# A change to a kernel

A Trainium2 kernel in raw Bass. Each change is traced through the code before it is run; then its result is given, and at the end why.

## The inputs

From the reference program:

~~~python
D_MODEL = 1024
BATCH = 1
SEQ = 512
DEPTH = 2
RET_HEADS = 4
RET_DK = 128
RET_DV = 256
RET_CHUNK = 128
SWA_Q_HEADS = 16
SWA_KV_HEADS = 2
SWA_HEAD_DIM = 64
WINDOW = 128
SWA_BLOCK = 128
D_FF = 2816
ROPE_THETA = 10000.0
NORM_EPS = 1e-6
MAX_POS_OFFSET = 1024
N_MOD = 9
RET_QK_WIDTH = RET_HEADS * RET_DK
RET_V_WIDTH = RET_HEADS * RET_DV
SWA_Q_WIDTH = SWA_Q_HEADS * SWA_HEAD_DIM
SWA_KV_WIDTH = SWA_KV_HEADS * SWA_HEAD_DIM
IN_SPLITS = (RET_QK_WIDTH, RET_QK_WIDTH, RET_V_WIDTH, RET_V_WIDTH, SWA_Q_WIDTH, SWA_KV_WIDTH, SWA_KV_WIDTH, D_MODEL, D_MODEL)
IN_COLS = sum(IN_SPLITS)
kernel_name = 'hybrid_retention_swa_macaron_adaln'
_drawn_inputs = setup_inputs
def setup_inputs(seed: int = 0) -> dict:
    key = jax.random.key(seed)
    ks = jax.random.split(key, 20)
    f32 = jnp.float32
    def dense(k, shape, fan_in, mult=1.0):
        return jax.random.normal(k, shape, f32) * (mult * fan_in ** -0.5)
    def gains(k, shape):
        return 1.0 + 0.05 * jax.random.normal(k, shape, f32)
    x = jax.random.normal(ks[0], (BATCH, SEQ, D_MODEL), f32)
    c = jax.random.normal(ks[1], (BATCH, D_MODEL), f32)
    offset = jax.random.randint(ks[2], (BATCH, 1), 0, MAX_POS_OFFSET, dtype=jnp.int32)
    positions = (offset + jnp.arange(SEQ, dtype=jnp.int32)[None, :]).astype(jnp.int32)
    return {
        'x': x,
        'c': c,
        'positions': positions,
        'norm_ffn1': gains(ks[3], (DEPTH, D_MODEL)),
        'norm_mix': gains(ks[4], (DEPTH, D_MODEL)),
        'norm_ffn2': gains(ks[5], (DEPTH, D_MODEL)),
        'final_norm': gains(ks[6], (D_MODEL,)),
        'w_ada': dense(ks[7], (DEPTH, D_MODEL, N_MOD * D_MODEL), D_MODEL, 0.5),
        'b_ada': 0.02 * jax.random.normal(ks[8], (DEPTH, N_MOD * D_MODEL), f32),
        'ffn1_w_up': dense(ks[9], (DEPTH, D_MODEL, 2 * D_FF), D_MODEL),
        'ffn1_w_down': dense(ks[10], (DEPTH, D_FF, D_MODEL), D_FF),
        'ffn2_w_up': dense(ks[11], (DEPTH, D_MODEL, 2 * D_FF), D_MODEL),
        'ffn2_w_down': dense(ks[12], (DEPTH, D_FF, D_MODEL), D_FF),
        'w_in': dense(ks[13], (DEPTH, D_MODEL, IN_COLS), D_MODEL),
        'sinks': jax.random.normal(ks[14], (DEPTH, SWA_Q_HEADS), f32),
        'w_branch_ret': dense(ks[15], (DEPTH, RET_V_WIDTH, D_MODEL), RET_V_WIDTH),
        'w_branch_swa': dense(ks[16], (DEPTH, SWA_Q_WIDTH, D_MODEL), SWA_Q_WIDTH),
        'w_out': dense(ks[17], (DEPTH, D_MODEL, D_MODEL), D_MODEL),
    }
def setup_inputs(seed=0):
    import zlib
    import numpy as np
    out = dict(_drawn_inputs(seed))
    spreads = {}
    factors = {'norm_ffn1': 5.276, 'norm_mix': 3.673, 'norm_ffn2': 5.129, 'sinks': 38.052}
    for name, (base, spread) in spreads.items():
        noise = np.random.default_rng([zlib.crc32(name.encode()), seed]).standard_normal(out[name].shape)
        drawn = base * np.exp(spread * noise) if base else spread * noise
        out[name] = jnp.asarray(drawn.astype(out[name].dtype))
    for name, factor in factors.items():
        out[name] = (out[name] * factor).astype(out[name].dtype)
    return out
~~~

## The kernel

This version passes the check below. Parts that the changes do not touch are left out, as marked.

~~~python
import numpy as np
import concourse.bass as bass
from concourse import mybir
from contextlib import ExitStack, contextmanager
D, T, DEPTH, P = 1024, 512, 2, 128
FF = 2816
KT = D // P
TT = T // P
FT = FF // P
HALF = FT // 2
RH, DV = 4, 256
QH, HD = 16, 64
EPS = 1e-6
MOD_TILES = 9 * KT
RQ, RK, RG, SQ, SK, SV, GR, GS = 0, 4, 16, 24, 32, 33, 34, 42
RV_COL = 1024
UP_UNIT, DOWN_UNIT = KT * P, HALF * P
HALF_PAIRS = HALF + KT // 2
FFN_PAIRS = 2 * HALF_PAIRS
V_PAIRS = 4
KV_PAIR = FFN_PAIRS
# ... lines 22 to 27 left out
LAYER_PAIRS = FFN2 + FFN_PAIRS
UNGATED = V_PAIRS
# ... lines 30 to 37 stand in the diff
LAYER_SIDES = 1 + 6 * RH
ADDED = KT - 2
H_IN_A = 2 * KT - HALF
LAYER_SHIFTS = 10
LAYER_USED = 2 + (KT - 1) + 2
LAG, SPREAD_AT = 3, 2
# ... lines 44 to 55 left out
K_ID, K_COL = 0, P
K_FOLD = K_COL + 8
K_DECAY = K_FOLD + P
K_MASK = K_DECAY + RH * T
# ... lines 60 to 64 left out
    for col, half in ((0, 64), (2, 32)):
# ... lines 66 to 77 left out
    for half in range(2):
# ... lines 79 to 83 left out
def decoder(nc, x, c, positions, norm_ffn1, norm_mix, norm_ffn2, final_norm, w_ada, b_ada,
            ffn1_w_up, ffn1_w_down, ffn2_w_up, ffn2_w_down, w_in, sinks, w_branch_ret,
            w_branch_swa, w_out, consts, out):
    F, R, I32 = mybir.dt.float32, mybir.dt.float32r, mybir.dt.int32
    ACT, ALU, AX = mybir.ActivationFunctionType, mybir.AluOpType, mybir.AxisListType
    ctx = ExitStack()
    with ctx:
        def sb(name, shape, dtype):
            return ctx.enter_context(nc.sbuf_tensor("sb_" + name, shape, dtype))
        def sem(name):
            return ctx.enter_context(nc.semaphore(name))
        XV = sb("x_or_values", [P, KT, T], F)
        Hhi, Hlo = sb("h_hi", [P, KT, T], R), sb("h_lo", [P, KT, T], R)
        Ahi, Alo = sb("a_hi", [P, 2 * KT, T], R), sb("a_lo", [P, 2 * KT, T], R)
# ... lines 98 to 100 left out
        K = sb("consts", [P, K_ALL], F)
# ... lines 102 to 106 left out
        mod = sb("mod", [P, MOD_TILES], F)
        gain = sb("gain", [P, KT], F)
        half_gate = sb("half_gate", [P, KT], F)
# ... lines 110 to 115 stand in the diff
        squares = view(0, 1024).rearrange("p (s t) -> p s t", s=2)
        square_sum = view(1024, T)
        merged_ret = view(0, 4096).rearrange("p (k t) -> p k t", t=T)
        ada_raw = [view(at, 1024).rearrange("p (k c) -> p k c", c=256) for at in (4096, 5120)]
        ada_acc = view(6144, 256)
# ... lines 121 to 127 stand in the diff
        side, work = view(6400, 512), view(6912, 512)
        tbuf = [view(7424 + 512 * s, 512) for s in range(3)]
        xtok = view(0, 4096).rearrange("p (t d) -> p t d", d=D)
        vec_rows = view(6400, 384).rearrange("p (a c) -> p a c", c=P)
        out_tok = view(0, 4096).rearrange("p (t d) -> p t d", d=D)
        first_raw = [view(at, D) for at in (4096, 5120, 8448)] + [K[:, K_DECAY + D * n:K_DECAY + D * (n + 1)] for n in range(3)] + [
            view(9472, D), view(10496, D), angle_tables[:, 0:D]]
        kept = [[view(D * (2 * p + s), D) if p + s < 2 else angle_tables[:, D:2 * D] for s in range(2)] for p in range(2)]
# ... lines 136 to 147 left out
        ident, ones = K[:, K_ID:K_ID + P], K[:, K_COL + 4:K_COL + 5]
# ... lines 149 to 156 left out
        pA = [ctx.enter_context(nc.psum_tensor(f"ps_proj{s}", [P, T], F)) for s in range(2)]
        pM = ctx.enter_context(nc.psum_tensor("ps_mid", [P, 4, T], F))
        pO = ctx.enter_context(nc.psum_tensor("ps_o", [P, T], F))
        pS = ctx.enter_context(nc.psum_tensor("ps_small", [P, T], F))
        last_banks = [pA[0], pA[1], pO, pS]
        pC, pU = pM[:, 3, :], pM[:, 2, 0:4]
        pair_banks = [pA, [pM[:, 0, :], pM[:, 1, :]], [pM[:, 2, :], pM[:, 3, :]]]
        first_sums = [pS[:, 16:18], pO[:, 0:2]]
        x_spill = nc.dram_tensor("x_spill", [P, KT * T], F, kind="Internal").ap()
        const_in, vec_in, tables_in = sem("const_in"), sem("vec_in"), sem("tables_in")
        x_in, kept_in = [sem(f"x_in{t}") for t in range(TT)], [[sem(f"kept_in{p}{s}") for s in range(2)] for p in range(2)]
# ... lines 168 to 170 left out
        bank_free = [sem("bank_free0"), sem("bank_free1")]
        first_in = [sem(f"first_in{n}") for n in range(2 * KT)]
        first_used, first_step, scale_sum, shift_sum_done, scale_col, scale_mod, first_col, first_mod = (
            sem(n) for n in ("first_used", "first_step", "scale_sum", "shift_sum_done", "scale_col", "scale_mod", "first_col", "first_mod"))
# ... lines 175 to 177 left out
        ada_fold, mod_done = sem("ada_fold"), sem("mod_done")
# ... lines 179 to 181 left out
        sq_ready, sq_used, ss_ready, rstd_ready, rb_ready = sem("sq_ready"), sem("sq_used"), sem("ss_ready"), sem("rstd_ready"), sem("rb_ready")
        gain_ready, gx_hi, gx_lo, h_used = sem("gain_ready"), sem("gx_hi"), sem("gx_lo"), sem("h_used")
        shift_read, shift_made, shift_ps, shift_cols, scaled = sem("shift_read"), sem("shift_made"), sem("shift_ps"), sem("shift_cols"), sem("scaled")
        row_ready = sem("row_ready")
        key_biased, sv_biased, sv_ps = sem("key_biased"), sem("sv_biased"), sem("sv_ps")
        t_ready, split_hi, split_lo = sem("t_ready"), sem("split_hi"), sem("split_lo")
        act_hi, act_lo = sem("act_hi"), sem("act_lo")
# ... lines 189 to 197 left out
        z_ready, y_first, y_last, o_first, o_last, stored = (sem(n) for n in ("z_ready", "y_first", "y_last", "o_first", "o_last", "stored"))
        carrier = {"sp": sem("sp_carrier"), "pool": sem("pool_carrier"), "dve": sem("dve_carrier")}
# ... lines 200 to 210 left out
            def mark(self, ins):
                ins.then_inc(self.sem, 1)
                self.n += 1
                self.made += 1
            def wait(self):
                self.eng.wait_ge(self.sem, self.base + self.n)
            @contextmanager
            def loop(self, first, end, each):
                start, made = self.base + self.n, self.made
                with self.eng.Fori(first, end) as i:
                    self.base, self.n = start + (i - first) * each, 0
                    yield i
                    assert self.made - made == each, self.made - made
                self.made = made + (end - first) * each
                self.base, self.n = start + (end - first) * each, 0
        def pair_no(l, off):
            return l * LAYER_PAIRS + off
        def gated_no(l, off):
            return l * LAYER_GATED + (off if off < V0 else off - UNGATED)
        def job_no(l, q):
            return l * JOBS + q - FIRST_JOBS
        def fold_no(l, n):
            return FOLDS * l + n
        GATE_FOLD, MIX_FOLD, REST_FOLD, NEXT_FOLD = 0, 1, 2, 3
# ... lines 235 to 238 left out
        FFN = (("ffn1", 0), ("ffn2", FFN2))
# ... lines 240 to 276 left out
        def _(sp):
# ... lines 278 to 282 left out
                    sp.sem_inc(carrier["sp"], 1)
                    sp.wait_ge(shift_read, shifts + s + 1)
                if carried:
                    sp.sem_inc(carrier["sp"], 1)
# ... lines 287 to 290 left out
                def up(i, b, carried=False, shifts=None):
                    for s in range(2):
                        load(b, s, up_v[f][l, s, HALF * half + i], carried=carried, shifts=shifts)
# ... lines 294 to 306 left out
            def first_block(n):
                at = D if n < KT else 0
# ... lines 309 to 312 left out
            for n in range(2 * KT):
# ... lines 314 to 320 left out
                if n == KT + TT - 1:
                    for s in range(2):
# ... lines 323 to 333 stand in the diff
            with sp.Fori(0, DEPTH) as l:
                with sp.If(l > 0):
# ... lines 336 to 361 left out
                for first, end in ((0, 4), (4, KT)):
# ... lines 363 to 365 left out
                    if first == 0:
                        sp.wait_ge(split_lo, LAYER_SPLITS * l + NORM_SPLIT["ffn2"])
                        sp.wait_ge(x_out, 16 * (l + 1))
                        sp.dma_start(XV[:, :, :].rearrange("p k t -> p (k t)"), x_spill).then_inc(x_back, 16)
                with sp.Fori(0, KT // 2) as j:
                    for s in range(2):
                        load(pair_no(l, OUT0) + j, s, sq_v["out"][l, 2 * j + s])
# ... lines 373 to 382 stand in the diff
            pool.wait_ge(const_in, 16 * 2)
# ... lines 384 to 389 stand in the diff
            pool.wait_ge(ang_done_r, 1)
            angles(pool, st, 2, cos_s[:, :], sin_s[:, :], angle_tmp).then_inc(ang_done_s, 1)
            def add_squares(no, k):
                pool.wait_ge(sq_ready, KT * no + k + 1)
# ... lines 394 to 397 left out
            def shift_products(l, name, b, p, ready, value, between=lambda: None):
# ... lines 399 to 403 left out
                for s in range(2):
# ... lines 405 to 411 left out
                    shift = mod[:, MOD_COL[name]:MOD_COL[name] + KT].unsqueeze(2).broadcast_to([P, KT, P])
                    pool.tensor_tensor(shift_tmp.rearrange("p (k c) -> p k c", c=P), raw[s][:, 0:UP_UNIT].rearrange("p (k c) -> p k c", c=P),
                                       shift, ALU.mult).then_inc(shift_read, 1)
                    pool.wait_ge(shift_read, no + 1)
                    pool.sem_inc(carrier["pool"], 1)
                    for n in (UP_UNIT // 2, UP_UNIT // 4):
                        st.mark(pool.tensor_tensor(shift_tmp[:, 0:n], shift_tmp[:, 0:n], shift_tmp[:, n:2 * n], ALU.add))
                        st.wait()
                        pool.sem_inc(carrier["pool"], 1)
                    pool.tensor_tensor(acc, shift_tmp[:, 0:P], shift_tmp[:, P:2 * P], ALU.add).then_inc(shift_made, 1)
            with st.loop(0, DEPTH, LAYER_SHIFTS * 2) as l:
                for k in range(1, ADDED):
                    add_squares(3 * l + 1, k)
                shift_products(l, "mix", pair_no(l, KV_PAIR), 0, mod_done, fold_no(l, MIX_FOLD) + 2,
                               lambda: add_squares(3 * l + 1, ADDED))
                pool.wait_ge(ss_ready, 3 * l + 2)
                pool.sem_inc(carrier["pool"], 1)
# ... lines 429 to 468 left out
        def _(act):
# ... lines 470 to 496 left out
            def load_job(l, q):
                for s in range(2):
                    act.wait_ge(ada_used, 2 * job_no(l, q) + s + 1)
                    act.dma_start(ada_raw[s], ada_v[l, q, s]).then_inc(ada_in[s], 16)
            def load_next_layers_job(l, n):
                with act.If(l < DEPTH - 1):
                    next_l = nc.s_assert_within(l + 1, 1, DEPTH - 1, skip_runtime_bounds_check_because="the last layer does not come here")
                    for s in range(2):
                        act.wait_ge(ada_used, 2 * job_no(l, JOBS + n) + s + 1)
                        act.dma_start(ada_raw[s], ada_v[next_l, n, s]).then_inc(ada_in[s], 16)
# ... lines 507 to 527 left out
                def gate(p):
                    act.wait_ge(scaled, 4 * l + 2 * f + p + 1)
                    act.wait_ge(bank_free[1], g0 + p + 1)
                    act.activation(side, work, ACT.Silu, bias=shift_col[:, 2 * p:2 * p + 1]).then_inc(bank_free[0], 1)
                def rest(p):
                    act.wait_ge(bank_free[1], g0 + p + 2)
                    act.activation(Ahi[:, p, :], work, ACT.Copy).then_inc(act_hi, 1)
# ... lines 535 to 555 left out
            def ffn(l, f):
                name, first = FFN[f]
                for half in range(2):
# ... lines 559 to 561 left out
                    def up(i, n_next, load=None, split_first=True):
# ... lines 563 to 572 left out
                        act.activation(Ahi[:, i, :], work, ACT.Copy).then_inc(act_hi, 1)
                    if half == 0:
                        if f:
                            first_pairs(l, f, lambda: None)
# ... lines 577 to 593 stand in the diff
                        end = half == 1 and isinstance(j, int) and j > 0
                        for s in range(2):
# ... lines 596 to 599 left out
                            if half == 1:
                                square(3 * l + (3 if f else 1), 2 * j + s, s, bank_free[s], g0 + HALF + j + 2)
                                in_next_layer(act, l, f, lambda: scaled_hi(3 * l + (3 if f else 1), 2 * j + s))
                                if f:
# ... lines 604 to 610 stand in the diff
                    down(KT // 2 - 1, UP_UNIT, None if half else next_job)
# ... lines 612 to 654 left out
            def first_layers_pairs():
# ... lines 656 to 667 stand in the diff
                act.wait_ge(rb_ready, 1)
# ... lines 669 to 690 stand in the diff
                b = pair_no(l, KV_PAIR)
# ... lines 692 to 748 left out
                    def gate(s):
                        act.wait_ge(unit_done, 2 * (b + 2) + s + 3)
                        act.wait_ge(rope_done, rope0 + 4 + 1)
                        if s:
                            act.wait_ge(bank_free[0], g + 2 + 2)
                        act.activation(side, pA[s][:, :], ACT.Tanh, scale=0.5).then_inc(swapped, 1)
# ... lines 755 to 814 left out
        def _(dve):
            st = Steps(dve, dve_step)
            dve.sem_inc(lo_ready, 2)
            for s in range(2):
                dve.sem_inc(bank_free[s], 1)
            for own in (rope_done, mod_done, o_done, act_lo, mg_lo):
# ... lines 821 to 827 stand in the diff
                dve.tensor_tensor(Wlo[s][:, 0:n], raw[s][:, 0:n], Whi[s][:, 0:n].bitcast(F), ALU.subtract).then_inc(lo_ready, 1)
            def ada_sum_job(l, q, slot):
                no = job_no(l, q)
                for k in range(KT):
# ... lines 832 to 836 left out
                    else:
                        ins = dve.scalar_tensor_tensor(ada_acc, ada_raw[s][:, k % 4, :], col, ada_acc, ALU.mult, ALU.add)
# ... lines 839 to 849 left out
            def ada_store(fold, q, n, bias):
                dve.wait_ge(ada_fold, fold + 1)
                for a in range(4):
                    rows = slice(32 * a, 32 * (a + 1))
                    last = dve.tensor_tensor(mod[rows, 2 * q:2 * (q + n)], pC[rows, 0:8 * n].rearrange("p (x a) -> p x a", a=4)[:, :, a],
                                             vcols[rows, bass.ds(64 + bias, 2 * n)], ALU.add)
                last.then_inc(mod_done, 1)
# ... lines 857 to 901 left out
                def gate(p):
                    dve.wait_ge(unit_done, 2 * (b0 + p) + 3)
                    dve.wait_ge(act_lo, a0 + p + 1)
                    dve.tensor_tensor(work, pair_banks[p][0][:, :], rstd_row, ALU.mult).then_inc(scaled, 1)
                def value(p):
                    dve.wait_ge(unit_done, 2 * (b0 + p) + 4)
                    dve.wait_ge(bank_free[0], g0 + p + 2)
                    dve.wait_ge(shift_cols, shift_no(l, name) // 2 + p + 1)
                    st.mark(dve.tensor_tensor(work, pair_banks[p][1][:, :], rstd_row, ALU.mult))
                    st.wait()
                    dve.scalar_tensor_tensor(work, work, shift_col[:, 2 * p + 1:2 * p + 2], side, ALU.add, ALU.mult).then_inc(bank_free[1], 1)
                def rest(p):
                    dve.wait_ge(act_hi, a0 + p + 1)
                    dve.tensor_tensor(Alo[:, p, :], work, Ahi[:, p, :].bitcast(F), ALU.subtract).then_inc(act_lo, 1)
# ... lines 916 to 961 left out
            def ffn(l, f):
                name, first = FFN[f]
                for half in range(2):
# ... lines 965 to 980 left out
                    def own_job(n):
                        n = HALF_JOBS * half + n
                        ada_sum_job(l, FIRST_JOBS + n, n)
                    def next_layers_job(n):
                        with dve.If(l < DEPTH - 1):
                            ada_sum_job(l, JOBS + n, n)
                    if half == 0:
                        if f:
                            first_pairs(l, f)
                        else:
                            with dve.If(l > 0):
# ... lines 992 to 1019 stand in the diff
                    def down(j, n_next):
                        first, end = half == 1 and isinstance(j, int) and j == 0, half == 1 and isinstance(j, int) and j > 0
                        no = 3 * l + (3 if f else 1)
                        for s in range(2):
# ... lines 1024 to 1028 left out
                            if first and s == 0:
# ... lines 1030 to 1033 left out
                                else:
                                    with dve.If(l < DEPTH - 1):
                                        dve.wait_ge(mod_done, fold_no(l, NEXT_FOLD) + 2)
                                        gain_of(next_layer(l), "ffn1", no)
# ... lines 1038 to 1052 stand in the diff
                first = dve.tensor_tensor(work, ps[:, :], cos[:, :], ALU.mult)
                if s is None:
                    st.mark(first)
                else:
                    first.then_inc(bank_free[s], 1)
# ... lines 1058 to 1093 left out
            def first_sum(n, acc, tile, done):
# ... lines 1095 to 1098 left out
                else:
                    dve.wait_ge(first_step, n)
                    ins = dve.scalar_tensor_tensor(acc, tile, col, acc, ALU.mult, ALU.add)
# ... lines 1102 to 1105 left out
            def first_columns(rows, n, at, bank, done, col):
                dve.wait_ge(first_used, done)
                diag = first_diag[:, 0:n * P].rearrange("p (m c) -> p m c", c=P)
                st.mark(dve.tensor_tensor(diag, rows.rearrange("p (m c) -> p m c", c=P), ident.unsqueeze(1).broadcast_to([P, n, P]), ALU.mult))
                st.wait()
                st.mark(dve.reduce_sum(first_red[:, 0:n], diag, AX.X))
                st.wait()
                dve.tensor_tensor(mod[:, at:at + n], first_red[:, 0:n], vcols[:, 64 + at:64 + at + n], ALU.add)
                dve.wait_ge(col, 1)
                return dve.tensor_tensor(mod[:, at + n:at + KT], bank[:, 0:KT - n], vcols[:, 64 + at + n:64 + at + KT], ALU.add)
# ... lines 1116 to 1129 left out
                if k == TT - 1:
                    split_weights(0, 1, UP_UNIT)
# ... lines 1132 to 1139 stand in the diff
            for k in range(3, KT):
                shift_block(k)
            def first_layers_pairs():
                def tile(k):
# ... lines 1144 to 1164 stand in the diff
                tile(1)
                split_weights(2, 0, UP_UNIT)
                dve.wait_ge(first_col, 1)
                dve.tensor_tensor(mod[:, 0:KT], pS[:, 0:KT], vcols[:, 64:64 + KT], ALU.add).then_inc(first_mod, 1)
                dve.wait_ge(first_mod, 1)
# ... lines 1170 to 1179 left out
                lo(4)
                tile(7)
# ... lines 1182 to 1203 stand in the diff
            st.wait()
            dve.sem_inc(dve_step, FIRST_PAIR_STEPS)
            with st.loop(0, DEPTH, LAYER_STEPS) as l:
# ... lines 1207 to 1209 left out
                    norm_tile(l, "mix", k)
# ... lines 1211 to 1217 left out
                dve.wait_ge(rb_ready, 4 * l + NORM_NO["mix"] + 1)
                tile(0)
                copy_shifts(l, "mix", 0)
                tile(1)
# ... lines 1222 to 1229 stand in the diff
                tile(3)
                lo(2)
# ... lines 1232 to 1390 left out
        def _(pe):
# ... lines 1392 to 1412 left out
            for k in range(TT, KT):
                if k == KT - 2:
                    pe.wait_ge(vec_in, 16 * (5 + DEPTH))
                    pe.transpose(pS[:, 0:64], vec_rows[0:64, 0, :], ident[0:64, 0:64])
                    for n in range(DEPTH):
                        last = pe.transpose(pS[:, 64 + MOD_TILES * n:64 + MOD_TILES * (n + 1)], vec_rows[0:MOD_TILES, 1 + n, :],
# ... lines 1419 to 1426 stand in the diff
                        pe.wait_ge(sq_ready, KT * no + KT)
# ... lines 1428 to 1434 stand in the diff
                pe.matmul(bank, Whi[s][:, w], lo, start=False, stop=False)
                return pe.matmul(bank, Wlo[s][:, w], hi, start=False, stop=last)
            def h_tile(k):
# ... lines 1438 to 1443 left out
            def unit(b, g, s, tiles, at=0, n=KT, waits={}, used=(), after={}, bank=None, freed=None):
                start_unit(b, g if freed is None else freed, s)
                bank = pA[s][:, :] if bank is None else bank
                for k in range(n):
                    if k in waits:
                        pe.wait_ge(*waits[k])
                    last = product(bank, s, k, *tiles(at + k), k == 0, k == n - 1)
                    if k in used:
                        last.then_inc(h_used, 1)
                    if k in after:
                        after[k]()
                last.then_inc(unit_done, 1)
            def shift_sums(l, name, p):
                pe.wait_ge(shift_made, shift_no(l, name) + 2 * p + 2)
# ... lines 1458 to 1473 stand in the diff
                pe.matmul(pC[:, 0:8 * n], fold_rows, ada_part[:, 8 * slot:8 * (slot + n)], start=True, stop=True).then_inc(ada_fold, 1)
            def spread_rstd(no, bank, at):
# ... lines 1476 to 1480 left out
            def first_columns(bank, n, acc):
                for m in range(n):
                    last = pe.matmul(bank[:, m:m + 1], acc[:, P * m:P * (m + 1)], ones, start=True, stop=True)
                return last
# ... lines 1485 to 1495 stand in the diff
                pe.wait_ge(scale_sum, 1)
                first_columns(pS[:, 240:240 + KT - SCALE_PE], KT - SCALE_PE, scale_acc).then_inc(scale_col, 1)
                idle(pair_banks[1][0], 3)
# ... lines 1499 to 1515 stand in the diff
                        pe.wait_ge(split_lo, k + 1)
                        last = product(pair_banks[2][0], 0, k, *tile(k), k == 0, k == KT - 1)
                        if k == KT - 1:
                            last.then_inc(unit_done, 1)
                    if k == LAG:
# ... lines 1521 to 1533 stand in the diff
                for half in range(2):
                    b0, g0 = pair_no(l, first + half * HALF_PAIRS), gated_no(l, first + half * HALF_PAIRS)
                    a0 = FT * (2 * l + f) + HALF * half
                    q0 = FIRST_JOBS + HALF_JOBS * half
# ... lines 1538 to 1560 left out
                    def down(j, between=lambda: None):
                        for s in range(2):
                            unit(b0 + HALF + j, g0 + HALF + j, s, a_tile, 0, HALF,
                                 {0: (act_lo, a0 + HALF), HALF - 1: (act_lo, a0 + HALF + 1)})
                            if s == 0:
# ... lines 1566 to 1577 stand in the diff
                            down(j)
# ... lines 1579 to 1598 left out
            def swa_values(no, half):
                for n in range(2):
                    blk = 2 * half + n
                    for kt in range(0 if blk else 1, 2):
                        for a in range(2):
                            at = T * a + 256 * n + P * kt
                            last = pe.matmul(pO[HD * a:HD * (a + 1), P * blk:P * (blk + 1)], sv_cur[:, blk - 1 + kt, :],
                                             probs_t[:, at:at + P], start=(kt == (0 if blk else 1)), stop=(kt == 1))
# ... lines 1607 to 1615 stand in the diff
                    if j == 4:
# ... lines 1617 to 1620 left out
                    pe.wait_ge(lo_ready, 2 * b + s + 3)
# ... lines 1622 to 1629 stand in the diff
                                pe.wait_ge(split_lo, LAYER_SPLITS * l + NORM_SPLIT["mix"] + k + 1)
# ... lines 1631 to 1744 left out
                ffn(l, 1)
# ... lines 1746 to 1758 stand in the diff
                if n == TT - 1:
                    pe.wait_ge(rstd_ready, 4 * DEPTH + 1)
# ... lines 1761 to 1778 left out
~~~

## The check

Each version is built for the chip and then run in the instruction-level simulator with its race detector on. The run must end, and the outputs must be finite and agree with the reference within bounds. A version can fail by a data race, a semaphore race, a deadlock, NaN or inf, wrong values, a read of memory that it has not written, or a refusal by the build. The simulator fills memory that was never written with NaN and refuses most reads of bytes that still belong to an earlier tile. The race detector takes semaphore waits and drains, with what follows from them, as order. Queue order serves between TensorE's matmuls and transposes, except in the row-tile case below; on another engine it does not order a compute instruction's write after an earlier compute instruction's read, whatever the distance. It also counts as data races, when nothing orders them, two engines on one PSUM bank and 32-partition quadrant, reads included; two matmuls from different row tiles of one tiling mode into one bank and quadrant; and two Pool instructions in which different Q7 cores both read or both write the same 16 partitions, the cores being counted from each operand's start partition. A wait on an engine's compute instruction covers its earlier compute instructions. Most reads of SBUF or PSUM bytes last written under another tensor's name are refused, padding included.

## Change 1, to the kernel above

~~~diff
--- before.py
+++ after.py
@@ -30,8 +30,8 @@
 LAYER_GATED = LAYER_PAIRS - UNGATED
 JOBS, FIRST_JOBS = 36, 8
 SCALE_PE, FIRST_BUFS = 4, 9
-HALF_JOBS = (JOBS - FIRST_JOBS) // 2
-GATE_JOBS, MIX_JOBS = HALF - 2, HALF + 4
+HALF_JOBS = HALF + KT // 2 - 2
+GATE_JOBS, MIX_JOBS = HALF - 3, HALF + 5
 FOLDS = 4
 LAYER_SPLITS = 4 * KT
 LAYER_ROPES = 1 + 4 * RH
@@ -110,6 +110,7 @@
         sink = sb("sinks", [P, DEPTH * QH], F)
         sm = sb("small", [P, 128], F)
         scratch = sb("scratch", [P, 12544], F)
+        ada_part = sb("ada_part", [P, 8 * (JOBS - FIRST_JOBS)], F)
         ret_last = sb("ret_last", [P, 2 * P], F)
         def view(at, n):
             return scratch[:, at:at + n]
@@ -121,7 +122,6 @@
         scale_acc, shift_sum = view(6912, (KT - SCALE_PE) * P), view(11520, D)
         first_diag, first_red = view(6400, SCALE_PE * P), view(7936, KT)
         ada_turned = view(8960, 256)
-        ada_part = view(9216, 8 * 28)
         shift_tmp = view(9472, 1024)
         shift_acc = [view(10496 + P * n, P) for n in range(4)]
         rstd_row = view(3584, 512)
@@ -323,11 +323,13 @@
                         load(1, s, up_v[0][0, s, 1])
             sp.wait_ge(xt_ps, 2 * TT)
             sp.wait_ge(ssq_done, TT)
-            for p in range(2):
+            def keep(p):
                 for s in range(2):
                     sp.dma_start(kept[p][s].rearrange("p (k c) -> p k c", c=P), up_v[0][0, s, p]).then_inc(kept_in[p][s], 16)
+            keep(0)
             for s in range(2):
                 load(2, s, up_v[0][0, s, 2])
+            keep(1)
             sp.wait_ge(first_step, 2 * KT - 1)
             sp.wait_ge(first_used, KT)
             tables()
@@ -373,10 +375,10 @@
                 ffn_loads(l, 1, 0)
                 ffn_loads(l, 1, 1)
             for n in range(TT):
-                sp.wait_ge(o_first, n + 1)
-                sp.wait_ge(o_last, n + 1)
-                sp.dma_start(out[0].rearrange("(t p) d -> p t d", p=P)[:, n, :], out_tok[:, n, :]).then_inc(stored, 16)
-            sp.wait_ge(stored, 16 * TT)
+                for done, at in ((o_first, 0), (o_last, T)):
+                    sp.wait_ge(done, n + 1)
+                    sp.dma_start(out[0, P * n:P * (n + 1), at:at + T], out_tok[:, n, at:at + T]).then_inc(stored, 16)
+            sp.wait_ge(stored, 16 * 2 * TT)
         @block.gpsimd
         def _(pool):
             st = Steps(pool, pool_step)
@@ -384,6 +386,22 @@
             pool.wait_ge(vec_in, 16 * (5 + DEPTH))
             pool.tensor_copy(pos_f[:, :], pos_i[:, :]).then_inc(pos_done, 1)
             pool.wait_ge(pos_done, 1)
+            pool.wait_ge(split_lo, KT)
+            pool.sem_inc(carrier["pool"], 1)
+            for s in range(2):
+                pool.wait_ge(kept_in[1][s], 16)
+                pool.sem_inc(carrier["pool"], 1)
+                shift = mod[:, 0:KT].unsqueeze(2).broadcast_to([P, KT, P])
+                st.mark(pool.tensor_tensor(shift_tmp.rearrange("p (k c) -> p k c", c=P), kept[1][s].rearrange("p (k c) -> p k c", c=P), shift, ALU.mult))
+                st.wait()
+                pool.sem_inc(carrier["pool"], 1)
+                for n in (UP_UNIT // 2, UP_UNIT // 4):
+                    st.mark(pool.tensor_tensor(shift_tmp[:, 0:n], shift_tmp[:, 0:n], shift_tmp[:, n:2 * n], ALU.add))
+                    st.wait()
+                    pool.sem_inc(carrier["pool"], 1)
+                pool.tensor_tensor(shift_acc[2 + s], shift_tmp[:, 0:P], shift_tmp[:, P:2 * P], ALU.add).then_inc(shift_made, 1)
+                pool.wait_ge(shift_made, 3 + s)
+                pool.sem_inc(carrier["pool"], 1)
             pool.wait_ge(unit_done, 2 * HALF + 3)
             angle_tmp = pos_i[:, :].bitcast(F)
             angles(pool, st, 0, cos_r[:, :], sin_r[:, :], angle_tmp).then_inc(ang_done_r, 1)
@@ -577,17 +595,16 @@
                         else:
                             with act.If(l > 0):
                                 first_pairs(l, f, lambda: None)
-                                up(2, UP_UNIT, lambda l, i: load_job(l, q0 + 1), False)
-                        job = (lambda l, i: load_next_layers_job(l, i - 2)) if f else (lambda l, i: load_job(l, q0 + i - 1))
+                                up(2, UP_UNIT, lambda l, i: load_job(l, q0), False)
+                        job = (lambda l, i: load_next_layers_job(l, i - 3)) if f else (lambda l, i: load_job(l, q0 + i - 2))
                         if f:
-                            up(2, UP_UNIT, job, False)
+                            up(2, UP_UNIT, lambda l, i: load_job(l, JOBS - 1), False)
                         with act.Fori(3, HALF - 1) as i:
                             up(i, UP_UNIT, job)
-                        up(HALF - 1, DOWN_UNIT, None if f else (lambda l, i: load_job(l, q0 + i - 1)))
+                        up(HALF - 1, DOWN_UNIT, job)
                     else:
                         own = None if f else (lambda l, i: load_job(l, q0 + i))
-                        up(0, UP_UNIT, (lambda l, i: load_next_layers_job(l, FIRST_JOBS)) if f else own)
-                        with act.Fori(1, HALF - 1) as i:
+                        with act.Fori(0, HALF - 1) as i:
                             up(i, UP_UNIT, own)
                         up(HALF - 1, DOWN_UNIT, own)
                     def down(j, n_next, load=None):
@@ -604,7 +621,7 @@
                                     in_last_layer(act, l, lambda: final_scale(2 * j + s))
                             if load and s == 0:
                                 load(l, j)
-                    next_job = (lambda l, j: load_job(l, q0 + HALF - 1 + half + j)) if f == 0 else None
+                    next_job = (lambda l, j: load_job(l, q0 + HALF - 2 + 2 * half + j)) if f == 0 else None
                     down(0, DOWN_UNIT, next_job)
                     with act.Fori(1, KT // 2 - 1) as j:
                         down(j, DOWN_UNIT, next_job)
@@ -656,12 +673,12 @@
                 def hi(*ks):
                     for k in ks:
                         norm_hi(0, "ffn1", k, 1)
-                def gate(p):
+                def gate(p, turn):
                     act.wait_ge(scaled, p + 1)
-                    act.wait_ge(bank_free[1], p + 1)
+                    act.wait_ge(bank_free[1], turn + 1)
                     act.activation(side, work, ACT.Silu, bias=shift_col[:, 2 * p:2 * p + 1]).then_inc(bank_free[0], 1)
-                def rest(p):
-                    act.wait_ge(bank_free[1], p + 2)
+                def rest(p, turn):
+                    act.wait_ge(bank_free[1], turn + 2)
                     act.activation(Ahi[:, p, :], work, ACT.Copy).then_inc(act_hi, 1)
                 split_weights(1, 0, UP_UNIT)
                 split_weights(1, 1, UP_UNIT)
@@ -669,22 +686,20 @@
                 act.activation(rstd_row, pO[:, :], ACT.Copy).then_inc(row_ready, 1)
                 split_weights(2, 0, UP_UNIT)
                 act.wait_ge(first_mod, 1)
+                load_job(0, FIRST_JOBS)
                 hi(0, 1)
                 split_weights(2, 1, UP_UNIT)
                 hi(2, 3, 4, 5, 6, 7)
-                load_job(0, FIRST_JOBS)
-                gate(0)
+                gate(0, 0)
                 split_weights(3, 0, UP_UNIT)
-                rest(0)
+                rest(0, 0)
                 split_weights(3, 1, UP_UNIT)
-                gate(1)
-                rest(1)
                 act.wait_ge(unit_done, 2 * 2 + 3)
-                act.wait_ge(bank_free[1], 3)
+                act.wait_ge(bank_free[1], 2)
                 act.activation(side, pair_banks[2][0], ACT.Silu).then_inc(bank_free[0], 1)
-                act.wait_ge(bank_free[1], 4)
-                act.activation(Ahi[:, 2, :], work, ACT.Copy).then_inc(act_hi, 1)
-                load_job(0, FIRST_JOBS + 1)
+                rest(2, 1)
+                gate(1, 2)
+                rest(1, 2)
             first_layers_pairs()
             with act.Fori(0, DEPTH) as l:
                 ffn(l, 0)
@@ -821,7 +836,7 @@
                 dve.sem_inc(own, 1)
             dve.sem_inc(ada_used, 2)
             dve.sem_inc(y_free, 2)
-            for own, n in ((sq_ready, KT), (sq_used, ADDED), (ss_ready, 1), (shift_read, 4), (shift_made, 4)):
+            for own, n in ((sq_ready, KT), (sq_used, ADDED), (ss_ready, 1), (shift_read, 4), (shift_made, 2)):
                 dve.sem_inc(own, n)
             def split_weights(b, s, n):
                 dve.wait_ge(hi_ready, 2 * b + s + 1)
@@ -992,28 +1007,22 @@
                                 made = st.made
                                 first_pairs(l, f)
                                 assert st.made - made == FIRST_PAIR_STEPS
-                                up(2, UP_UNIT, lambda n: own_job(1), False)
-                        job = (lambda n: next_layers_job(n - 2)) if f else (lambda n: own_job(n - 1))
+                                up(2, UP_UNIT, lambda n: own_job(0), False)
+                        job = (lambda n: next_layers_job(n - 3)) if f else (lambda n: own_job(n - 2))
                         if f:
-                            up(2, UP_UNIT, job, False)
+                            up(2, UP_UNIT, lambda n: ada_sum_job(l, JOBS - 1, JOBS - 1 - FIRST_JOBS), False)
                         with st.loop(3, HALF - 1, 0) as i:
                             up(i, UP_UNIT, job)
-                        up(HALF - 1, DOWN_UNIT, None if f else (lambda n: own_job(n - 1)))
+                        up(HALF - 1, DOWN_UNIT, job)
+                        if f:
+                            last = FIRST_JOBS + GATE_JOBS + MIX_JOBS
+                            ada_store(fold_no(l, REST_FOLD), last, JOBS - last, MOD_TILES * l + 2 * last)
                         if f == 0:
                             ada_store(fold_no(l, GATE_FOLD), FIRST_JOBS, GATE_JOBS, MOD_TILES * l + 2 * FIRST_JOBS)
-                        else:
-                            with dve.If(l < DEPTH - 1):
-                                ada_store(fold_no(l, NEXT_FOLD), 0, FIRST_JOBS, nc.s_assert_within(
-                                    MOD_TILES * (l + 1), MOD_TILES, MOD_TILES * (DEPTH - 1),
-                                    skip_runtime_bounds_check_because="the last layer does not come here"))
                         halve_gate(l, name)
                     else:
                         own = None if f else own_job
-                        def early_job(n):
-                            with dve.If(l < DEPTH - 1):
-                                ada_sum_job(l, JOBS + FIRST_JOBS, 0)
-                        up(0, UP_UNIT, early_job if f else own)
-                        with st.loop(1, HALF - 1, 0) as i:
+                        with st.loop(0, HALF - 1, 0) as i:
                             up(i, UP_UNIT, own)
                         up(HALF - 1, DOWN_UNIT, own)
                     mixed = FIRST_JOBS + GATE_JOBS
@@ -1038,15 +1047,21 @@
                             if half == 1:
                                 in_next_layer(dve, l, f, lambda: scaled_lo(no, 2 * j + s))
                     down(0, DOWN_UNIT)
+                    first_own = HALF - 2 + 2 * half
                     if f == 0:
-                        own_job(HALF - 1 + half)
+                        own_job(first_own)
                     with st.loop(1, KT // 2 - 1, 0) as j:
                         down(j, DOWN_UNIT)
                         if f == 0:
-                            own_job(HALF - 1 + half + j)
+                            own_job(first_own + j)
                     down(KT // 2 - 1, UP_UNIT)
                     if f == 0 and half == 0:
-                        own_job(HALF + KT // 2 - 2)
+                        own_job(first_own + KT // 2 - 1)
+                    if f and half == 0:
+                        with dve.If(l < DEPTH - 1):
+                            ada_store(fold_no(l, NEXT_FOLD), 0, FIRST_JOBS, nc.s_assert_within(
+                                MOD_TILES * (l + 1), MOD_TILES, MOD_TILES * (DEPTH - 1),
+                                skip_runtime_bounds_check_because="the last layer does not come here"))
             def rope(no, side_no, ps, cos, sin, outs, s=None):
                 dve.wait_ge(swapped, side_no + 1)
                 dve.wait_ge(rope_done, no + 1)
@@ -1132,8 +1147,8 @@
             def shift_block(k):
                 first_sum(KT + k, shift_sum, first_raw[(KT + k) % FIRST_BUFS], shift_sum_done)
             shift_block(0)
+            shift_block(1)
             split_weights(1, 0, UP_UNIT)
-            shift_block(1)
             rstd_of(TT, 1.0 / D, ssq_done, TT, sums=ssq)
             shift_block(2)
             split_weights(1, 1, UP_UNIT)
@@ -1144,21 +1159,21 @@
                     norm_tile(0, "ffn1", k, 0)
                 def lo(k):
                     norm_lo(0, "ffn1", k)
-                def gate(p):
+                def gate(p, turn):
                     dve.wait_ge(shift_ps, p + 1)
                     dve.tensor_copy(shift_col[:, 2 * p:2 * p + 2], first_sums[p]).then_inc(shift_cols, 1)
                     dve.wait_ge(unit_done, 2 * p + 3)
-                    dve.wait_ge(act_lo, p + 1)
+                    dve.wait_ge(act_lo, turn + 1)
                     dve.tensor_tensor(work, pair_banks[p][0][:, :], rstd_row, ALU.mult).then_inc(scaled, 1)
-                def value(p):
+                def value(p, turn):
                     dve.wait_ge(unit_done, 2 * p + 4)
-                    dve.wait_ge(bank_free[0], p + 2)
+                    dve.wait_ge(bank_free[0], turn + 2)
                     dve.wait_ge(shift_cols, p + 1)
                     st.mark(dve.tensor_tensor(work, pair_banks[p][1][:, :], rstd_row, ALU.mult))
                     st.wait()
                     dve.scalar_tensor_tensor(work, work, shift_col[:, 2 * p + 1:2 * p + 2], side, ALU.add, ALU.mult).then_inc(bank_free[1], 1)
-                def rest(p):
-                    dve.wait_ge(act_hi, p + 1)
+                def rest(p, turn):
+                    dve.wait_ge(act_hi, turn + 1)
                     dve.tensor_tensor(Alo[:, p, :], work, Ahi[:, p, :].bitcast(F), ALU.subtract).then_inc(act_lo, 1)
                 dve.wait_ge(row_ready, 1)
                 tile(0)
@@ -1182,22 +1197,20 @@
                 lo(5)
                 lo(6)
                 lo(7)
-                gate(0)
+                gate(0, 0)
                 split_weights(3, 0, UP_UNIT)
-                value(0)
-                rest(0)
+                value(0, 0)
+                rest(0, 0)
                 split_weights(3, 1, UP_UNIT)
-                gate(1)
-                value(1)
-                rest(1)
                 dve.wait_ge(unit_done, 2 * 2 + 4)
-                dve.wait_ge(bank_free[0], 4)
-                dve.wait_ge(act_lo, 3)
+                dve.wait_ge(bank_free[0], 3)
+                dve.wait_ge(act_lo, 2)
                 dve.tensor_tensor(work, side, pair_banks[2][1], ALU.mult).then_inc(bank_free[1], 1)
-                dve.wait_ge(act_hi, 3)
-                dve.tensor_tensor(Alo[:, 2, :], work, Ahi[:, 2, :].bitcast(F), ALU.subtract).then_inc(act_lo, 1)
-                for n in range(2):
-                    ada_sum_job(0, FIRST_JOBS + n, n)
+                rest(2, 1)
+                gate(1, 2)
+                value(1, 2)
+                rest(1, 2)
+                ada_sum_job(0, FIRST_JOBS, 0)
             first_layers_pairs()
             dve.wait_ge(tables_in, 32)
             st.mark(dve.tensor_scalar(sink[:, :], sink[:, :], -1.0, None, ALU.mult))
@@ -1222,8 +1235,6 @@
                 lo(0)
                 dve.wait_ge(row_ready, stage_no(l, "mix") + 1)
                 scaled_unit(0, rq)
-                rest = FIRST_JOBS + GATE_JOBS + MIX_JOBS
-                ada_store(fold_no(l, REST_FOLD), rest, JOBS - rest, MOD_TILES * l + 2 * rest)
                 tile(2)
                 lo(1)
                 scaled_unit(1, rk)
@@ -1419,8 +1430,9 @@
                                             ident[0:MOD_TILES, 0:MOD_TILES])
                     last.then_inc(cols_ps, 1)
                 first_rows(k, scale_rows)
-            def sum_squares(no):
-                for part, tile in enumerate((square_sum, squares[:, 1, :])):
+            def sum_squares(no, parts=(0, 1)):
+                for part in parts:
+                    tile = squares[:, 1, :] if part else square_sum
                     if part == 0:
                         pe.wait_ge(sq_used, ADDED * (no + 1))
                     else:
@@ -1428,7 +1440,8 @@
                     for t in range(TT):
                         last = pe.matmul(pS[:, t:t + 1], tile[:, P * t:P * (t + 1)], ones,
                                          start=(part == t == 0), stop=(part == 1), skip_group_check=True)
-                last.then_inc(ss_ready, 1)
+                if part:
+                    last.then_inc(ss_ready, 1)
             def product(bank, s, k, hi, lo, first, last):
                 w = slice(P * k, P * (k + 1))
                 pe.matmul(bank, Whi[s][:, w], hi, start=first, stop=False)
@@ -1458,16 +1471,15 @@
                 for n in (2 * p, 2 * p + 1):
                     last = pe.matmul(pU[:, n:n + 1], shift_acc[n], ones, start=True, stop=True)
                 last.then_inc(shift_ps, 1)
-            def first_pair(l, name, b, g, used=(), between=None):
+            def first_pair(l, name, b, g, used=(), sums_first=False):
                 no = stage_no(l, name)
                 def spread():
                     spread_rstd(4 * l + NORM_NO[name], pO, 0).then_inc(rb_ready, 1)
                 unit(b, g, 0, h_tile, waits={k: (gx_lo, KT * no + k + 1) for k in range(KT)}, after={2: lambda: sum_squares(no)})
-                if between:
+                if sums_first:
                     shift_sums(l, name, 0)
-                    between()
                 unit(b, g, 1, h_tile, used=used, after={SPREAD_AT: spread})
-                if not between:
+                if not sums_first:
                     shift_sums(l, name, 0)
             def fold_jobs(fold, end, slot, n):
                 pe.wait_ge(ada_part_done, end)
@@ -1485,11 +1497,18 @@
             def idle(bank, n):
                 for _ in range(n):
                     pe.matmul(bank, ident, XV[:, 0, :], start=True, stop=True)
-            def kept_columns(p, s):
-                pe.wait_ge(kept_in[p][s], 16)
-                for k in range(KT):
-                    last = pe.matmul(first_sums[p][:, s:s + 1], kept[p][s][:, P * k:P * (k + 1)], mod[:, k:k + 1], start=(k == 0), stop=(k == KT - 1))
+            def kept_columns(s, first, end):
+                if first == 0:
+                    pe.wait_ge(kept_in[0][s], 16)
+                for k in range(first, end):
+                    last = pe.matmul(first_sums[0][:, s:s + 1], kept[0][s][:, P * k:P * (k + 1)], mod[:, k:k + 1], start=(k == 0), stop=(k == KT - 1))
                 return last
+            def kept_sums():
+                pe.wait_ge(row_ready, 1)
+                pe.wait_ge(shift_made, 4)
+                for s in range(2):
+                    last = pe.matmul(first_sums[1][:, s:s + 1], shift_acc[2 + s], ones, start=True, stop=True)
+                last.then_inc(shift_ps, 1)
             def first_layers_pairs():
                 pe.wait_ge(xt_act, 2 * TT)
                 idle(pair_banks[1][0], 1)
@@ -1499,17 +1518,13 @@
                 for s in range(2):
                     unit(0, 0, s, h_tile, waits={} if s else {k: (gx_lo, k + 1) for k in range(KT)})
                 unit(1, 1, 0, h_tile, bank=pair_banks[1][0], freed=0, after={SPREAD_AT: lambda: spread_rstd(0, pO, 0).then_inc(rb_ready, 1)})
-                unit(1, 1, 1, h_tile, bank=pair_banks[1][1], freed=0, used=range(H_IN_A, KT - 1))
-                pe.wait_ge(shift_sum_done, 1)
-                first_columns(pS[:, 0:KT], KT, shift_sum).then_inc(first_col, 1)
-                idle(pair_banks[2][0], 1)
-                pe.wait_ge(first_mod, 1)
-                for s in range(2):
-                    last = kept_columns(0, s)
-                last.then_inc(shift_ps, 1)
+                def shift_columns():
+                    pe.wait_ge(shift_sum_done, 1)
+                    first_columns(pS[:, 0:KT], KT, shift_sum).then_inc(first_col, 1)
+                unit(1, 1, 1, h_tile, bank=pair_banks[1][1], freed=0, used=range(H_IN_A, KT - 1), after={KT - 2: shift_columns})
+                idle(pair_banks[2][0], 2)
                 def tile(k):
                     return normalised("ffn1", k)
-                pe.wait_ge(row_ready, 1)
                 start_unit(2, 0, 0)
                 for k in range(KT + LAG):
                     if k < KT:
@@ -1521,13 +1536,13 @@
                         start_unit(2, 0, 1)
                     if k >= LAG:
                         last = product(pair_banks[2][1], 1, k - LAG, *tile(k - LAG), k == LAG, k == KT + LAG - 1)
-                    if k in (1, LAG + 1):
-                        sums = kept_columns(1, int(k > LAG))
-                        if k > LAG:
+                    if 1 <= k <= 4:
+                        sums = kept_columns((k - 1) // 2, 4 * ((k - 1) % 2), 4 * ((k - 1) % 2) + 4)
+                        if k == 4:
                             sums.then_inc(shift_ps, 1)
                 last.then_inc(unit_done, 1)
-                for s in range(2):
-                    unit(3, 3, s, tile, freed=1)
+                unit(3, 3, 0, tile, freed=1)
+                unit(3, 3, 1, tile, freed=1, after={2: kept_sums})
             first_layers_pairs()
             def ffn(l, f):
                 name, first = FFN[f]
@@ -1566,12 +1581,17 @@
                                 between()
                     def fold_next():
                         with pe.If(l < DEPTH - 1):
+                            pe.wait_ge(mod_done, fold_no(l, REST_FOLD) + 2)
                             fold_jobs(fold_no(l, NEXT_FOLD), job_no(l, JOBS + FIRST_JOBS), 0, FIRST_JOBS)
                     mixed, rest = GATE_JOBS, GATE_JOBS + MIX_JOBS
                     if half == 0:
-                        down(0, fold_next if f else (lambda: fold_jobs(fold_no(l, GATE_FOLD), job_no(l, FIRST_JOBS + mixed), 0, mixed)))
+                        if f:
+                            fold_jobs(fold_no(l, REST_FOLD), job_no(l, JOBS), rest, JOBS - FIRST_JOBS - rest)
+                        down(0, (lambda: None) if f else (lambda: fold_jobs(fold_no(l, GATE_FOLD), job_no(l, FIRST_JOBS + mixed), 0, mixed)))
                         with pe.Fori(1, KT // 2) as j:
                             down(j)
+                        if f:
+                            fold_next()
                     elif f == 0:
                         down(0, lambda: fold_jobs(fold_no(l, MIX_FOLD), job_no(l, FIRST_JOBS + rest), mixed, MIX_JOBS))
                         with pe.Fori(1, KT // 2) as j:
@@ -1607,9 +1627,7 @@
                 return last
             with pe.Fori(0, DEPTH) as l:
                 ffn(l, 0)
-                rest = GATE_JOBS + MIX_JOBS
-                first_pair(l, "mix", pair_no(l, KV_PAIR), gated_no(l, KV_PAIR), range(KT - 1),
-                           lambda: fold_jobs(fold_no(l, REST_FOLD), job_no(l, JOBS), rest, JOBS - FIRST_JOBS - rest))
+                first_pair(l, "mix", pair_no(l, KV_PAIR), gated_no(l, KV_PAIR), range(KT - 1), True)
                 pe.wait_ge(shift_cols, shift_no(l, "mix") // 2 + 1)
                 for j in range(2 * V_PAIRS):
                     b, s = pair_no(l, V0 + j // 2), j % 2
@@ -1622,8 +1640,6 @@
                     for t in range(TT):
                         if j == 4:
                             pe.wait_ge(v_done, 2 * TT * l + t + 1)
-                        if j == 0 and t == TT - 1:
-                            pe.wait_ge(mod_done, fold_no(l, REST_FOLD) + 2)
                         for kk in range(2):
                             k = 2 * (j % 4) + kk
                             if j < 4 and t == 0:
@@ -1746,13 +1762,15 @@
             def turn(bank, n, k, first):
                 return pe.transpose(bank[:, P * (k - first):P * (k - first + 1)], XV[:, k, P * n:P * (n + 1)], ident)
             half = KT // 2
+            sum_squares(3 * DEPTH, (0,))
             for k in range(half):
+                if k == half // 2:
+                    sum_squares(3 * DEPTH, (1,))
                 pe.wait_ge(z_ready, k + 1)
                 for n in range(TT):
                     last = turn(pM[:, n, :], n, k, 0)
                     if k == half - 1:
                         last.then_inc(y_first, 1)
-            sum_squares(3 * DEPTH)
             for s in range(2):
                 pe.wait_ge(bank_free[s], LAYER_GATED * DEPTH + 1)
             for n in range(TT):
~~~

### Trace

1. The diff, in order.
- Constants: `HALF_JOBS` 14 to 13, `GATE_JOBS` 9 to 8, `MIX_JOBS` 15 to 16.
- `ada_part` leaves scratch for its own tensor, 224 columns.
- SP: kept weights of pair 1 load after `load(2, s)`. The output is stored in halves and `stored` ends at 128.
- Pool: pair 1's shift products are new (`shift_tmp`, `shift_acc[2..3]`, `shift_made`).
- ACT and DVE: job numbering moves, job 35 goes to ffn2, the early job disappears, REST and NEXT stores move, and pair 2 is gated before pair 1. The `shift_made` seed drops from 4 to 2.
- PE: `sum_squares` splits in two, REST and NEXT folds move, `kept_columns` is cut in quarters, `kept_sums` is new, and waits on `first_mod`, `row_ready` and `mod_done` move or go.

2. Job coverage, ffn1 half 0 (q0 = 8). Job 8 comes from `load_job(0, FIRST_JOBS)` or, for l > 0, `up(2)`. i = 3 gives job 9, i = 10 gives 16. Down gives `q0 + 9 + j`, 17..20. Half 1 has q0 = 21: i = 0..10 gives 21..31, and down j = 0..2 gives 21+11+j = 32..34, with None at j = 3. ffn2's `up(2)` gives 35, and i = 3..10 gives next-layer jobs 0..7. DVE matches: slots 0, 1..8, 9..12, 13..23, 24..26, 27, then 0..7. Nothing is skipped or doubled, so `ada_used` numbering stays consecutive.

3. Folds. GATE waits for `job_no(l, 16)` = 36l+8, jobs 8..15, slots 0..7. MIX waits for 36l+24, jobs 16..31, slots 8..23; job 31 is summed in the last up. REST covers slots 24..27 after 36l+28. NEXT covers slots 0..7 after 36l+36. REST is tiles 64..71, the last of nine groups of eight, needed by ffn2's gate. DVE stores REST directly before `halve_gate(l, name)`. The body of `halve_gate` is left out. A hidden wait on REST during the mix phase would block; every printed mix wait is on `MIX_FOLD`.

4. Can the REST store deadlock? DVE waits for `ada_fold` 4l+3 after `up(HALF - 1, ...)`. PE issues that fold before `down(0)`, needing only job 35, summed at `up(2)`. NEXT: PE folds after all downs and waits for `mod_done` REST+2, which DVE has already posted, and DVE stores after its own last down. The two orders agree.

5. Bank `pC` = `pM[:, 3, :]`. The removed PE wait `mod_done` REST+2 guarded DVE's read before the mix phase reused the bank. Is the MIX read now unguarded? Pool's mix `shift_products` waits for `mod_done` MIX+2, and its `shift_made` gates PE's `shift_sums`, which precedes the value units. NEXT's overwrite of REST has the explicit wait. In the next layer, GATE waits for DVE's `ada_part_done`, which follows the NEXT store.

6. Pool's new block. It waits for `split_lo` ≥ 8, after `lo(7)`. `shift_tmp` (9472..10495) and `shift_acc[2..3]` (10752..11007) overlap `first_raw[6]` and `[7]`. DVE's reads of these precede `first_mod`, and PE's row matmuls precede `first_col`, for which DVE waited before `lo(7)`. The loads into them were consumed by then. `mod[:, 0:KT]` is written before the same point. Each kept tile has its own wait at 16. Products 1024 → 512 → 256 → 128 carry a `st.wait()` between stages, and the write at s = 1 follows `wait_ge(shift_made, 3 + s)`. All operands are SBUF, each core on its own partitions. The `cos`/`sin` writes over `kept[1][1]` come after `shift_made` 4.

7. `shift_made`: seed 2 plus 2 from Pool gives 4, as before. Pool's wait for 3 needs its own increment. PE's wait for 4 needs both. `shift_read` keeps seed 4 and the new block does not touch it.

8. Does anything cycle there? SP reaches `keep(1)` after `load(2, s)`, which needs the splits of pair 1; those need neither kept tile. `lo(7)` does not need pair 3. PE blocks in unit (3, 1) after k = 2 until Pool finishes, while DVE has already done `split_weights(3, 1, ...)` before `gate(1, 2)`. No cycle forms.

9. PE's missing `first_mod` wait. The first `kept_columns` is at k = 1, reading `mod` and writing `pS[:, 16:18]`. DVE reads `pS[:, 0:KT]` for that `mod`. PE has waited for `split_lo` ≥ 2. ACT's `hi(0, 1)` follows `wait_ge(first_mod, 1)`, and `lo` consumes `hi`, so `split_lo` 2 comes after it. The quarters are s0: 0..3, 4..7; s1: 0..3, 4..7 at k = 1..4, with `start` only at 0. Nothing else writes `pS` between, so the written-bits stay right.

10. `pO`: ACT reads it for `rstd_row`. `kept_sums` waits for `row_ready` before overwriting it. `shift_acc` [128,128] against `ones` [128,1] gives a column of 128, the sum over input rows. `shift_ps` becomes 1, then 2, as `gate(p, turn)` expects. `shift_columns` inside unit (1, 1) keeps its `shift_sum_done` wait, whose producer precedes DVE's tiles, and writes a bank other than `pM[:, 1, :]`.

11. Reordered gates by hand. Turn 0: `bank_free[0]` 2, `bank_free[1]` 2, `act_hi` 1, `act_lo` 2. Pair 2: ACT waits for `bank_free[1]` 2, posts `bank_free[0]` 3; DVE waits for 3 and `act_lo` 2, posts `bank_free[1]` 3; `rest(2, 1)` waits for 3, giving `act_hi` 2, `act_lo` 3. Pair 1, turn 2: DVE waits for `act_lo` 3, posts `scaled` 2; ACT waits for `bank_free[1]` 3, posts `bank_free[0]` 4; then `bank_free[1]` 4, `act_hi` 3, `act_lo` 4. `side` and `work` are each released before rewriting. Final counts match the old ones, and PE reads these A tiles only after the `a0 + HALF` waits.

12. `load_job(0, FIRST_JOBS)` moves earlier and writes 4096..6143, formerly `first_raw[0..1]`. The seed lets `ada_used` pass, but ACT has waited for `first_mod`, covering DVE's sums and, through `first_col`, PE's reads.

13. The tail. `sum_squares` part 0 writes `pS`, part 1 follows two transpose groups into `pM`, and the bits in `pS` survive. Waiting for the last square needs no transpose, PE's downs being issued already. `out_tok` overlaps `square_sum`, but the stated tail waits for `rstd_ready`, which follows the sums. Half stores wait for `o_first` for columns 0..511 and `o_last` for the rest; the copy lines are left out, yet `y_first` holds tiles 0..3. Eight DMAs give `stored` 128, awaited only in full; the Trainium skill's page "DMA: Bandwidth & Descriptors" warns about intermediate counts, and none is used.

14. `ada_part` adds 896 bytes per partition; the total cannot be formed from the printed lines. It is now outside scratch, so slots 24..26 survive the mix phase until ffn2's REST fold, as that move requires.

15. Weighing: no fault was found. The riskiest new access is Pool's write of `shift_tmp` over the first blocks, closed by `pool.wait_ge(split_lo, KT)`. What remains is hidden waits on REST and the space total. The forecast is a pass.

Verdict before the run: it passes the check (chance of passing: 80 in 100).

### Result

The version passed the check. It also gave the right result on a Trainium2 chip.

## Why change 1 passed

A near version deadlocked:

~~~text
DeadlockException: Deadlock detected!
simulate(): machine quiescent with 53 timeline(s) still parked — deadlock:
  core 0 I-1015: parked on SemWait { wait: SyncWait { sync_type: semaphore, id: 115, ant_name: Some("unit_done"), wait_mode: sem_ge_imm, wait_value: Some(25), wait_reg: None }, receive_overhead_ns: 35 }
  core 0 I-11276: parked on SemWait { wait: SyncWait { sync_type: semaphore, id: 114, ant_name: Some("lo_ready"), wait_mode: sem_ge_reg, wait_value: None, wait_reg: Some("SP_tmp_214") }, receive_overhead_ns: 0 }
[cut]
~~~

From that version to this one:

~~~diff
--- before.py
+++ after.py
@@ -387,4 +387,20 @@
             pool.tensor_copy(pos_f[:, :], pos_i[:, :]).then_inc(pos_done, 1)
             pool.wait_ge(pos_done, 1)
+            pool.wait_ge(split_lo, KT)
+            pool.sem_inc(carrier["pool"], 1)
+            for s in range(2):
+                pool.wait_ge(kept_in[1][s], 16)
+                pool.sem_inc(carrier["pool"], 1)
+                shift = mod[:, 0:KT].unsqueeze(2).broadcast_to([P, KT, P])
+                st.mark(pool.tensor_tensor(shift_tmp.rearrange("p (k c) -> p k c", c=P), kept[1][s].rearrange("p (k c) -> p k c", c=P), shift, ALU.mult))
+                st.wait()
+                pool.sem_inc(carrier["pool"], 1)
+                for n in (UP_UNIT // 2, UP_UNIT // 4):
+                    st.mark(pool.tensor_tensor(shift_tmp[:, 0:n], shift_tmp[:, 0:n], shift_tmp[:, n:2 * n], ALU.add))
+                    st.wait()
+                    pool.sem_inc(carrier["pool"], 1)
+                pool.tensor_tensor(shift_acc[2 + s], shift_tmp[:, 0:P], shift_tmp[:, P:2 * P], ALU.add).then_inc(shift_made, 1)
+                pool.wait_ge(shift_made, 3 + s)
+                pool.sem_inc(carrier["pool"], 1)
             pool.wait_ge(unit_done, 2 * HALF + 3)
             angle_tmp = pos_i[:, :].bitcast(F)
@@ -422,20 +438,4 @@
                         pool.sem_inc(carrier["pool"], 1)
                     pool.tensor_tensor(acc, shift_tmp[:, 0:P], shift_tmp[:, P:2 * P], ALU.add).then_inc(shift_made, 1)
-            pool.wait_ge(split_lo, KT)
-            pool.sem_inc(carrier["pool"], 1)
-            for s in range(2):
-                pool.wait_ge(kept_in[1][s], 16)
-                pool.sem_inc(carrier["pool"], 1)
-                shift = mod[:, 0:KT].unsqueeze(2).broadcast_to([P, KT, P])
-                st.mark(pool.tensor_tensor(shift_tmp.rearrange("p (k c) -> p k c", c=P), kept[1][s].rearrange("p (k c) -> p k c", c=P), shift, ALU.mult))
-                st.wait()
-                pool.sem_inc(carrier["pool"], 1)
-                for n in (UP_UNIT // 2, UP_UNIT // 4):
-                    st.mark(pool.tensor_tensor(shift_tmp[:, 0:n], shift_tmp[:, 0:n], shift_tmp[:, n:2 * n], ALU.add))
-                    st.wait()
-                    pool.sem_inc(carrier["pool"], 1)
-                pool.tensor_tensor(shift_acc[2 + s], shift_tmp[:, 0:P], shift_tmp[:, P:2 * P], ALU.add).then_inc(shift_made, 1)
-                pool.wait_ge(shift_made, 3 + s)
-                pool.sem_inc(carrier["pool"], 1)
             with st.loop(0, DEPTH, LAYER_SHIFTS * 2) as l:
                 for k in range(1, ADDED):
~~~

The easiest place to break is the new handshake between Pool and PE. `kept_sums` runs inside `unit(3, 3, 1, tile, freed=1, after={2: kept_sums})` and waits for `shift_made` 4. DVE seeds only 2 (`(shift_made, 2)`), so both missing increments must come from Pool's two new products. A unit increments `unit_done` only after its last k, so PE cannot finish unit (3, 1) until Pool has run them.

Here Pool's block stands before `pool.wait_ge(unit_done, 2 * HALF + 3)`, which is 25. It depends on `split_lo` 8 and the `kept_in[1][s]` loads, and neither needs unit (3, 1).

In the near version the block came after that wait and after the angles. By the waits `2 * p + 3` and `2 * p + 4`, unit (3, 0) brings `unit_done` to 9 and unit (3, 1) would bring it to 10. PE stood at `shift_made` 4 before that tenth count, while Pool stood at 25. The message prints `unit_done` with value 25 for I-1015. It does not name the engine; it is likely Pool's wait. I-11276, on `lo_ready` through an SP register, is likely downstream. The deciding rule comes from the code: an engine's later increment cannot meet a wait that its own earlier wait depends on. The message shows the stop.

The trace in hindsight. The forecast was right. Steps 7 and 8 came nearest to the deciding fact: seed 2 plus Pool's two increments makes 4, and PE blocks in unit (3, 1) after k = 2 until Pool finishes. Step 8 then says "No cycle forms" after checking loads and splits, without noting that the block precedes Pool's `unit_done` 25 wait, whose position the near version shows to be decisive. Step 15 names Pool's write of `shift_tmp` over the first blocks as the riskiest access instead. The pass settles the doubts on a hidden wait on REST in the mix phase (step 3) and on space (step 14). Steps 3, 13 and 14 rested partly on left-out lines: `halve_gate`, the `out_tok` copies and the full allocation.

To carry over. When a change makes PE wait inside a unit for new Pool work, check that the Pool work stands before every Pool wait that needs that unit's `unit_done` or a later one.
